# A change to a kernel

A Trainium2 kernel in raw Bass. Each change is traced through the code before it is run; then its result is given, and at the end why.

## The inputs

From the reference program:

~~~python
D_MODEL = 1024
BATCH = 1
SEQ = 256
DEPTH = 2
N_MIXERS = 4
D_FF = 2816
MEM_LEN = 256
X_HEADS = 4
X_HEAD_DIM = 128
X_WIDTH = X_HEADS * X_HEAD_DIM
POOL_WINDOWS = (2, 4, 8, 16)
POOL_GROUPS = len(POOL_WINDOWS)
POOL_GROUP_DIM = D_MODEL // POOL_GROUPS
DIFF_HEAD_DIM = 64
DIFF_HEADS = D_MODEL // (2 * DIFF_HEAD_DIM)
DIFF_QK = DIFF_HEADS * 2 * DIFF_HEAD_DIM
DIFF_V = DIFF_HEADS * 2 * DIFF_HEAD_DIM
Q_BLOCK = 128
MLSTM_HEADS = 4
MLSTM_HEAD_DIM = D_MODEL // MLSTM_HEADS
MLSTM_CONV = 4
MLSTM_CHUNK = 64
GLA_HEADS = 4
GLA_KEY_DIM = D_MODEL // 2 // GLA_HEADS
GLA_VALUE_DIM = D_MODEL // GLA_HEADS
GLA_GATE_RANK = 16
GLA_TAU = 16.0
GLA_CHUNK = 64
NORM_EPS = 1e-6
SUBLN_EPS = 1e-5
POOL_IN = D_MODEL + X_WIDTH
DIFF_IN = 2 * DIFF_QK + DIFF_V + X_WIDTH
MLSTM_IN = 4 * D_MODEL + 2 * MLSTM_HEADS + X_WIDTH
GLA_IN = 2 * GLA_HEADS * GLA_KEY_DIM + 2 * D_MODEL + GLA_GATE_RANK + X_WIDTH
MIX_OUT = D_MODEL + X_WIDTH
DEPTH_2 = 1
HEAD_DIM = 64
MOBA_HEADS = 8
def setup_inputs(seed=0):
    out = dict(first_inputs(seed))
    for name, value in second_inputs(seed + 1).items():
        if name != "x":
            out[name + "_2"] = value
    return out
def setup_inputs(seed=0):
    import zlib
    import numpy as np
    out = dict(_drawn_inputs(seed))
    spreads = {}
    factors = {'mem_norm_g': 6.435,
     'b_ada_2': 3.271,
     'norm_attn_2': 6.142,
     'norm_ffn_2': 6.134,
     'norm_final_2': 2.776}
    for name, (base, spread) in spreads.items():
        noise = np.random.default_rng([zlib.crc32(name.encode()), seed]).standard_normal(out[name].shape)
        drawn = base * np.exp(spread * noise) if base else spread * noise
        out[name] = __import__('jax').numpy.asarray(drawn.astype(out[name].dtype))
    for name, factor in factors.items():
        out[name] = (out[name] * factor).astype(out[name].dtype)
    return out
~~~

## The kernel

This version passes the check below. Parts that the changes do not touch are left out, as marked.

~~~python
import math
import concourse.bass as bass
from concourse import mybir
from contextlib import ExitStack
F32 = mybir.dt.float32
F32R = mybir.dt.float32r
I32 = mybir.dt.int32
U32 = mybir.dt.uint32
ALU = mybir.AluOpType
ACT = mybir.ActivationFunctionType
AX = mybir.AxisListType
D = 1024
T = 256
KT = D // 128
# ... lines 15 to 27 left out
def program(nc, a, out):
    ctx = ExitStack()
    stage_a = ExitStack()
    def sb(name, shape, dt=F32, where=None):
        return (where or ctx).enter_context(nc.sbuf_tensor(name, shape, dt))
    def sem(name):
        return ctx.enter_context(nc.semaphore(name))
    xT = sb("xT", [128, KT, T])
    ident = sb("ident", [128, 128])
    ones = sb("ones", [128, 128])
    cols = sb("cols", [128, 104])
    modc = sb("modc", [128, 48])
# ... lines 40 to 45 stand in the diff
    lam = sb("lam", [128, 384])
    st = sb("st", [128, 32])
    M = sb("M", [128, 3072 + 8704])
    WR = sb("WR", [128, 2, 4096], F32, stage_a)
    WH = sb("WH", [128, 2, 2048], F32R, stage_a)
    WL = sb("WL", [128, 2, 2048], F32R, stage_a)
    hTh = sb("hTh", [128, KT, T], F32R, stage_a)
    hTl = sb("hTl", [128, KT, T], F32R, stage_a)
    actH = sb("actH", [128, FT, T], F32R, stage_a)
    actL = sb("actL", [128, FT, T], F32R, stage_a)
# ... lines 56 to 81 left out
    P = PA + [PX[:, i // 2, (i % 2) * 512:(i % 2) * 512 + 512] for i in range(4)]
# ... lines 83 to 85 left out
    def view(at, *shape):
        n = math.prod(shape)
        v = M[:, at:at + n]
        if len(shape) == 1:
            return v
        names = "abcd"[:len(shape)]
        return v.rearrange(f"p ({' '.join(names)}) -> p {' '.join(names)}",
                           **dict(zip(names[1:], shape[1:])))
    NT = view(0, KT, T)
# ... lines 95 to 99 left out
    MX = 3072
# ... lines 101 to 117 left out
    otok = view(MX, 8, 2, 128)
# ... lines 119 to 121 left out
    hQ, hK, hV = view(MX, 8, T), view(MX + 2048, 8, T), view(MX + 4096, 2, 1024)
    W2 = 128 + T
    iQ, iK = view(MX + 6144, 2, T), view(MX + 6656, T)
    pen = view(MX + 6912, W2)
    LBP = view(0, 2, 2, W2)
    PTP = view(2 * 2 * W2, 2, 2 * W2)
# ... lines 128 to 134 stand in the diff
    v16, i16, i16f = (view(at, 16, 16) for at in (2048, 2304, 2560))
    i16 = i16.bitcast(U32)
    gs, pos = view(2816, 8, 16), view(2944, 8, 16).bitcast(U32)
    pQ = view(MX, 4, 2, T)
    cand = view(0, 8, 16, 16)
    diag = view(MX + 7168, 2, NG, 128)
    tmpf = view(MX + 2048, D)
    skT = view(MX + 4096, 16, 128)
# ... lines 143 to 150 left out
    skin = view(MX + 6144, 16, 128)
# ... lines 152 to 155 left out
    eidx = view(MX + 8192, 256).bitcast(I32)
    gate = view(MX + 8448, 2, 8, 16)
    gatec = view(MX + 8448, 256)
    G_NORM, G_MEM, G_POOL, G_ATT, G_FFN, G_C, G_FIN, G_DIFF = 0, 48, 56, 64, 72, 80, 88, 96
    names = """x_landed mem_landed rows_landed rel_spread rel_landed rel_stored iden_ready const_ready x_tr x_in mem_tr mem_in
        cols_tr cols_ready silc_ready hi_ready lo_ready half_used bank_free sq_ready ss_ready std_ready
        hn_ready hh_ready hl_ready sil_ready act_hi act_lo x_ready dve_chain pool_chain ada_landed ada_sum
        ada_done mod_ready gmod_ready lam_landed lam_ready lam_exp neglam_ready inv_ready pad_ready pooled_ready pool_hi pool_lo
        group_done mix_hi mix_lo score_done logits_ready neg_max exp_done rsum_ready prob_ready
        diffp_ready tr_done pt_ready o_done o_hi o_ready bias_ready dist_ready osq_ready oss_ready ostd_ready
# ... lines 166 to 172 stand in the diff
    v_landed = [sem(f"v_landed{i}") for i in range(4)]
    last_landed = [sem(f"last_landed{i}") for i in range(NG)]
    b_landed = [sem("b_landed0"), sem("b_landed1")]
# ... lines 176 to 178 left out
    def raw(slot, kind, h):
        r = WR[:, slot, :]
        if kind == "cols":
# ... lines 182 to 201 left out
    phases = {}
# ... lines 203 to 207 left out
        phases[name] = dict(U=state["U"], C=c0, n=n, nc=len(chunks) - c0)
        state["U"] += n
    def cols_phase(name, w, starts, index=False):
        def add():
# ... lines 212 to 260 left out
    X_AFTER = {n: 4 * (i + 1) for i, n in enumerate(
        ["input", "down00", "pool_out", "down01", "down10", "diff_out", "down11", "final", "out2"])}
    ATT = dict(mem0=0, mem1=4, diff=8, moba=16, dsa=24)
    NORMS = dict(up00=(0, G_NORM, 0), mem=(1, G_MEM, 1), pool_in=(2, G_NORM + 8, 2), up01=(3, G_NORM + 16, 3),
# ... lines 265 to 276 left out
    HN = dict(mem=0, in2=1, wq=2)
    LAM_INIT = 0.8 - 0.6 * math.exp(-0.3 * 1)
    diff_posted = {o: phases["diff_in"]["E"] + j + 1 for j, o in enumerate(DIFF_ORDER)}
    def heads_of(kind):
        if kind in ("mem0", "mem1"):
            l = int(kind[3])
            xq = xq1 if l else xq0
            return [dict(a=ATT[kind] + h, qk=[(xq[:, h], memK[:, l, h])], v=lambda s, h=h: memV[:, l, s, h * 128:h * 128 + 128],
                         scale=128.0 ** -0.5, base=4 * l, rows=(0, 128), tile=8 + h, diff=False) for h in range(4)]
# ... lines 286 to 330 left out
    def _(sp):
# ... lines 332 to 339 left out
        for r, at, src, n in loads:
# ... lines 341 to 382 left out
    def _(pool):
        chain = Chain(pool, S["pool_chain"])
# ... lines 385 to 404 left out
        base = chain.n
# ... lines 406 to 441 left out
        chain.n = base + 12 * 4
        for t, cols_of_t in enumerate(PAIR_SUM):
# ... lines 444 to 446 left out
            chain(nc.gpsimd.affine_select(out=dist[:, cols_of_t], in_=dist[:, cols_of_t], compare_op=ALU.is_ge, fill=-NEG,
                                          base=128 * t, pattern=keys, channel_multiplier=1))
# ... lines 449 to 484 left out
        def gather_u(n):
# ... lines 486 to 489 left out
            if n == EARLY:
                pool.wait_ge(S["half_used"], len(half_of))
# ... lines 492 to 504 left out
    def _(pe):
        mm = nc.tensor.matmul
        def product(o, wh, wl, xh, xl, first, last, skip=False):
# ... lines 508 to 510 left out
        def cols_half(U, u, E, e, wait_bank=True, pieces=None, between=None, name=None):
# ... lines 512 to 518 left out
            for i, (b, k) in enumerate(order):
                if i == KT and between:
                    between()
                if pieces is not None and i % 4 == 0:
                    pe.wait_ge(S["hl_ready"], 4 * pieces + k // 2 + 1)
# ... lines 524 to 526 left out
            last.then_inc(S["half_used"], 1)
        def values_half(U, E, name=None):
# ... lines 529 to 539 left out
            last.then_inc(S["half_used"], 1)
        def rows_half(U, kt0, first, last_half):
# ... lines 542 to 547 left out
            if last_half:
                for d in range(KT):
                    for kk in range(2):
                        last = one(kk, d)
                    if d % 2 and d < KT - 1:
                        last.then_inc(S["update_done"], 1)
# ... lines 554 to 557 left out
            last.then_inc(S["half_used"], 1)
        def ada(name, h):
# ... lines 560 to 563 left out
            if i == 8:
                pe.wait_ge(S["rcol_ready"], 1)
            if i:
                pe.wait_ge(S["mod_ready"], i)
            bank = P[2] if name == "diff_in" else P[7]
            if name.startswith("down"):
                pe.wait_ge(S["bank_free"], phases["up" + name[4:]]["E"] + FT)
# ... lines 571 to 585 stand in the diff
            n, _, m = NORMS[name]
            U, E = phases[name]["U"], phases[name]["E"]
            def statistics():
                if n:
                    pe.wait_ge(S["std_ready"], n)
                pe.wait_ge(S["sqs_ready"], m + 1)
                mm(stat_bank(name)[:, 0:T], ones[:], NT[:, 0], start=True, stop=True).then_inc(S["ss_ready"], 1)
# ... lines 593 to 613 left out
        def attention(units, dense):
# ... lines 615 to 643 left out
                        last = nc.tensor.transpose(P[x["base"] + 2][:, s * T + t * 128:s * T + t * 128 + 128],
                                                   LB[:, a % 2, t, s * 128:s * 128 + 128], ident[:])
                last.then_inc(S["tr_done"], 1)
            def weighted(x):
# ... lines 648 to 651 left out
                if x["diff"]:
# ... lines 653 to 657 left out
                    mm(P[7][:, 128:256], pt[:, 256:384], v[:, 1], start=False, stop=True).then_inc(S["o_done"], 1)
# ... lines 659 to 695 left out
        def mem_transposes():
# ... lines 697 to 699 left out
            pe.wait_ge(S["std_ready"], 1)
            rows_to_columns(memin, "mem_tr")
        def mem_statistics(v):
            if v == 4:
                pe.wait_ge(S["std_ready"], 1)
                pe.wait_ge(S["sqs_ready"], NORMS["mem"][2] + 1)
                pe.wait_ge(S["bank_free"], phases["up00"]["E"] + FT)
                mm(P[6][:, 0:T], ones[:], NT[:, 0], start=True, stop=True).then_inc(S["ss_ready"], 1)
# ... lines 708 to 727 left out
        for g in range(4):
# ... lines 729 to 736 left out
            last.then_inc(S["group_done" if g % 2 == 0 else "half_used"], 1)
# ... lines 738 to 746 left out
        pe.wait_ge(S["rstd_made"], NORMS["diff_in"][2])
        for t in range(2):
            last = nc.tensor.transpose(P[2][:, t * 128:t * 128 + 128], rstd[:, t * 128:t * 128 + 128], ident[:])
        last.then_inc(S["rcol_tr"], 1)
# ... lines 751 to 776 left out
        out_half(2)
        subnorm(1)
        for v in range(3, 6):
# ... lines 780 to 793 stand in the diff
        u, o = U % 2, P[bank0("in2") + E % 2]
        pe.wait_ge(S["lo_ready"], U + 1)
        pe.wait_ge(S["bank_free"], E - 1)
        for k in range(KT):
            c = k * 256
            product(o[:, 0:T], WH[:, u, c:c + 128], WL[:, u, c:c + 128], hTh[:, k], hTl[:, k], k == 0, k == KT - 1)
# ... lines 800 to 807 left out
        last.then_inc(S["half_used"], 1)
        half("in2", 2)
        pe.wait_ge(S["ik_sq"], 1)
        mm(P[6][:, 0:T], ones[:], relu2[:, 0], start=True, stop=True).then_inc(S["ik_ss"], 1)
# ... lines 812 to 841 left out
        def pair_weighted(i):
# ... lines 843 to 845 left out
            for c in range(2):
                r, h = slice(64 * c, 64 * c + 64), 2 * i + c
                mm(P[7][r, T:2 * T], hV[:, 0, h * 64:h * 64 + 64], PTP[:, a % 2, c * T:c * T + T], start=True, stop=False,
                   skip_group_check=True)
# ... lines 850 to 856 left out
        for i in range(PAIRS + 1):
# ... lines 858 to 864 left out
                if OUT2_SLOTS[i] == 0:
                    pe.wait_ge(S["bank_free"], p["E"] + 14)
                out2_half(OUT2_SLOTS[i])
# ... lines 868 to 886 stand in the diff
                pe.wait_ge(S["sk_ready"], 4)
                pe.wait_ge(S["htok_ready"], 2)
            pe.wait_ge(S["bank_free"], p["E"] + j + 1)
            if j >= 2:
                pe.wait_ge(S["s_ready"], j - 1)
            for t in range(2):
                for b in range(2):
                    last = mm(P[2 + j % 2][:, t * 256 + b * 128:t * 256 + b * 128 + 128], pQ[:, j % 4, b, t * 128:t * 128 + 128],
# ... lines 895 to 909 left out
        def rows_of_x(t):
            if t:
                pe.wait_ge(S["xtok_ready"], 2)
            for q in range(2):
                for k in range(4):
                    last = nc.tensor.transpose(P[4 + q][:, k * 128:k * 128 + 128],
                                               xT[:, 4 * q + k, t * 128:t * 128 + 128], ident[:])
                last.then_inc(S["xtok_tr"], 1)
        for j in range(8):
# ... lines 919 to 924 stand in the diff
                experts(j - 4)
        subkey_scores(7)
# ... lines 927 to 944 left out
    def _(act):
        copy = ACT.Copy
        def split(U):
            if U >= len(half_of):
                return
            c, h = half_of[U]
            kind = chunks[c][0]
            if U >= 2:
                act.wait_ge(S["half_used"], U - 1)
            act.wait_ge(raw_landed[c % 2], slot_loads[c])
            if kind == "group":
                nc.scalar.activation(WH[:, U % 2, 0:1024], WR[:, c % 2, h * 1024:h * 1024 + 1024], copy).then_inc(S["hi_ready"], 1)
            else:
                nc.scalar.activation(split_view(WH, U % 2, kind), raw(c % 2, kind, h), copy).then_inc(S["hi_ready"], 1)
        def split_loop(U, r, par):
            c, h = half_of[U]
# ... lines 961 to 981 stand in the diff
            for q in range(4):
                act.wait_ge(S["x_ready"], base + q + 1)
                for k in (2 * q, 2 * q + 1):
                    last = nc.scalar.activation(xh[:, k], xT[:, k], copy, scale=cols[:, gain + k:gain + k + 1])
                last.then_inc(S["hh_ready"], 1)
# ... lines 987 to 989 left out
            for q in range(4):
                nc.scalar.activation(NT[:, 2 * q:2 * q + 2], xT[:, 2 * q:2 * q + 2], ACT.Square).then_inc(S["sq_ready"], 1)
        def late_std(name):
            n = NORMS[name][0]
            act.wait_ge(S["ss_ready"], n + 1)
            nc.scalar.activation(rstd[:], stat_bank(name)[:, 0:T], ACT.Sqrt, bias=eps[:, 0:1], scale=1.0 / D)\
                .then_inc(S["std_ready"], 1)
        def gate_silu(E, s, j):
            act.wait_ge(S["bank_free"], E + 1)
            if j >= 2:
                act.wait_ge(S["prod_ready"], s - 1)
            nc.scalar.activation(SIL[:, j % 2], GUP[:, j % 2, 0], ACT.Silu).then_inc(S["sil_ready"], 1)
        def hi_act(s, j, tile):
            act.wait_ge(S["prod_ready"], s)
            nc.scalar.activation(tile, PRD[:, j % 2], copy).then_inc(S["act_hi"], 1)
        def ffn(i, f, base, first=None, between=None):
# ... lines 1006 to 1010 left out
            def step(j):
# ... lines 1012 to 1099 left out
        def mem_norm(v):
            if v == -1:
                for q in range(4):
                    act.wait_ge(S["mem_tr"], q + 1)
                    nc.scalar.activation(memT[:, 2 * q:2 * q + 2].rearrange("p a b -> p (a b)"), P[q][:], copy).then_inc(S["mem_in"], 1)
            if v == 0:
                act.wait_ge(S["prod_ready"], FT)
                for q in range(4):
                    act.wait_ge(S["mem_in"], q + 1)
                    nc.scalar.activation(NT[:, 2 * q:2 * q + 2], memT[:, 2 * q:2 * q + 2], ACT.Square).then_inc(S["sq_ready"], 1)
            if v == 4:
                late_std("mem")
            if v == 6:
                act.wait_ge(S["half_used"], phases["down00"]["U"])
                for q in range(4):
                    act.wait_ge(S["hn_ready"], 4 * HN["mem"] + q + 1)
                    nc.scalar.activation(hTh[:, 2 * q:2 * q + 2], NT[:, 2 * q:2 * q + 2], copy).then_inc(S["hh_ready"], 1)
        ffn(0, 0, 0, silu_c, mem_norm)
        act.wait_ge(S["hl_ready"], 8)
# ... lines 1119 to 1129 left out
        act.wait_ge(S["half_used"], p["U"] + 6)
        for g in range(4):
            act.wait_ge(S["pooled_ready"], g + 1)
            nc.scalar.activation(hTh[:, 2 * g:2 * g + 2], ptmp[:, 2 * g:2 * g + 2], copy).then_inc(S["pool_hi"], 1)
# ... lines 1134 to 1137 left out
        for j in range(2):
            for g in (2 * j, 2 * j + 1):
# ... lines 1140 to 1142 left out
                nc.scalar.activation(actH[:, 2 * g:2 * g + 2], ptmp[:, 2 * g:2 * g + 2], copy).then_inc(S["mix_hi"], 1)
# ... lines 1144 to 1149 left out
        nc.scalar.activation(small[:, 2:4], small[:, 0:2], ACT.Exp).then_inc(S["lam_exp"], 1)
# ... lines 1151 to 1178 left out
        p = phases["diff_out"]
        split(p["U"] + 4)
        subnorm_hi(1)
# ... lines 1182 to 1201 stand in the diff
        act.wait_ge(S["bank_free"], p["E"] + 2)
        nc.scalar.activation(relu2[:, 0], ikraw[:, 0:T], ACT.Square).then_inc(S["ik_sq"], 1)
        split(p["U"] + 4)
        act.wait_ge(S["ik_ss"], 1)
        nc.scalar.activation(rstd[:], P[6][:, 0:T], ACT.Sqrt, bias=eps[:, 0:1], scale=1.0 / 128).then_inc(S["ik_std"], 1)
# ... lines 1207 to 1230 left out
        def pair_pt(i):
# ... lines 1232 to 1234 left out
            nc.scalar.activation(PTP[:, a % 2], PXF[:, 1024:1024 + 2 * W2], copy).then_inc(S["pt_ready"], 1)
        def pair_result(i):
            act.wait_ge(S["o_done"], ATT["moba"] + i + 1)
            nc.scalar.activation(actH[:, i], P[7][:, T:2 * T], copy).then_inc(S["o_hi"], 1)
        pair_exps(0)
        for i in range(PAIRS + 1):
# ... lines 1241 to 1248 left out
            if i in OUT2_SLOTS:
                split(phases["out2"]["U"] + OUT2_SLOTS[i] + 2)
            if i < PAIRS:
                pair_pt(i)
        split(phases["out2"]["U"] + 5)
        act.wait_ge(S["x_ready"], X_AFTER["out2"])
        act.dma_start(skin, a["peer_subkeys_2"][0].rearrange("h q n d -> n (h q) d")).then_inc(S["sk_landed"], 16)
        def peer_tiles():
# ... lines 1257 to 1263 stand in the diff
        p = phases["wq"]
        def scores_out(j):
            act.wait_ge(S["sk_scores"], j + 1)
            for t in range(2):
                last = nc.scalar.activation(sks[t][:, 2 * j:2 * j + 2].rearrange("p a b -> p (a b)"),
                                            P[2 + j % 2][:, t * 256:t * 256 + 256], copy)
# ... lines 1270 to 1286 left out
        def rows_out(t):
            for q in range(2):
                act.wait_ge(S["xtok_tr"], 2 * t + q + 1)
                nc.scalar.activation(xtok[:, t, q * 512:q * 512 + 512], P[4 + q][:], copy).then_inc(S["xtok_ready"], 1)
# ... lines 1291 to 1310 left out
        for q in range(2):
            nc.scalar.activation(P[4 + q][:], htok1[:, q * 512:q * 512 + 512], copy).then_inc(S["htok_moved"], 1)
        def variance(t):
            act.wait_ge(S["xf_ready"], t + 1)
            nc.scalar.activation(tmpf, xtok[:, t], ACT.Square, accum_out=small[:, 44 + t:45 + t]).then_inc(S["fss_ready"], 1)
            act.wait_ge(S["fss_ready"], t + 1)
            nc.scalar.activation(small[:, 46 + t:47 + t], small[:, 44 + t:45 + t], ACT.Sqrt, bias=eps[:, 0:1], scale=1.0 / D)\
                .then_inc(S["fstd_ready"], 1)
# ... lines 1319 to 1329 left out
    def _(dve):
        chain = Chain(dve, S["dve_chain"])
        tt, ts, stt = nc.vector.tensor_tensor, nc.vector.tensor_scalar, nc.vector.scalar_tensor_tensor
        def split(U):
            if U >= len(half_of):
                return
            c, h = half_of[U]
            kind = chunks[c][0]
            dve.wait_ge(S["hi_ready"], U + 1)
            if kind == "group":
                tt(WL[:, U % 2, 0:1024], WR[:, c % 2, h * 1024:h * 1024 + 1024], WH[:, U % 2, 0:1024].bitcast(F32), ALU.subtract)\
                    .then_inc(S["lo_ready"], 1)
            else:
                tt(split_view(WL, U % 2, kind), raw(c % 2, kind, h), split_view(WH, U % 2, kind).bitcast(F32), ALU.subtract)\
                    .then_inc(S["lo_ready"], 1)
        def split_loop(U, r):
            c, h = half_of[U]
# ... lines 1347 to 1377 stand in the diff
            _, gain, m = NORMS[name]
            xh, xl = operands(name)
            dve.wait_ge(S["hh_ready"], 4 * m + q + 1)
            for k in (2 * q, 2 * q + 1):
                last = stt(xl[:, k], xT[:, k], cols[:, gain + k:gain + k + 1], xh[:, k].bitcast(F32), ALU.mult, ALU.subtract)
            last.then_inc(S["hl_ready"], 1)
        def late_rstd(name):
            dve.wait_ge(S["std_ready"], NORMS[name][0] + 1)
            nc.vector.reciprocal(rstd[:], rstd[:]).then_inc(S["rstd_made"], 1)
            dve.wait_ge(S["rstd_made"], max(NORMS[name][2], 1))
        def post_scaled(U, E, dst, bank=4):
            dve.wait_ge(S["half_used"], U + 1)
            tt(dst, P[bank + E % 2][:].rearrange("p (a b) -> p a b", a=2), rstd[:].unsqueeze(1).broadcast_to([128, 2, T]), ALU.mult)\
                .then_inc(S["bank_free"], 1)
        def post_values(U, E, dst, bank=4):
            dve.wait_ge(S["half_used"], U + 1)
# ... lines 1394 to 1396 left out
        def post_copy(U, E, dst, bank=4):
            dve.wait_ge(S["half_used"], U + 1)
            nc.vector.tensor_copy(dst, P[bank + E % 2][:].rearrange("p (a b) -> p a b", a=2)).then_inc(S["bank_free"], 1)
        def ada(name, h):
            i = ADA.get((name, h))
            if i is not None:
                dve.wait_ge(S["ada_done"], i + 1)
                tt(modc[:, 4 * i:4 * i + 4], P[2 if name == "diff_in" else 7][:, 0:4], badac[:, 4 * i:4 * i + 4], ALU.add).then_inc(S["mod_ready"], 1)
        def sum_squares(name):
            dve.wait_ge(S["sq_ready"], 4 * NORMS[name][0] + 4)
            chain(tt(NT[:, 0:4], NT[:, 0:4], NT[:, 4:8], ALU.add))
            chain(tt(NT[:, 0:2], NT[:, 0:2], NT[:, 2:4], ALU.add))
            tt(NT[:, 0], NT[:, 0], NT[:, 1], ALU.add).then_inc(S["sqs_ready"], 1)
        updates = []
        def add_update(U, gain, after=None):
            n = 3 * len(updates)
            updates.append(U)
            for q in range(4):
                if q < 3:
                    dve.wait_ge(S["update_done"], n + q + 1)
                else:
                    dve.wait_ge(S["half_used"], U)
# ... lines 1419 to 1424 left out
                last.then_inc(S["x_ready"], 1)
# ... lines 1426 to 1434 left out
        def ffn(i, f, after=None, between=None):
            p = phases[f"up{i}{f}"]
            U, E, s0 = p["U"], p["E"], FT * (2 * i + f)
            def normalised(u, e, s, j):
                dve.wait_ge(S["half_used"], u + 1)
                if j >= 2:
                    dve.wait_ge(S["sil_ready"], s - 1)
                    dve.wait_ge(S["prod_ready"], s - 1)
                tt(GUP[:, j % 2], P[4 + (E + j) % 4][:].rearrange("p (a b) -> p a b", a=2),
                   rstd[:].unsqueeze(1).broadcast_to([128, 2, T]), ALU.mult).then_inc(S["bank_free"], 1)
            def product(e, s, j):
# ... lines 1446 to 1449 left out
                tt(PRD[:, j % 2], SIL[:, j % 2], GUP[:, j % 2, 1], ALU.mult).then_inc(S["prod_ready"], 1)
            def lo_act(s, j, lo, hitile):
                dve.wait_ge(S["act_hi"], s + 1)
                tt(lo, PRD[:, j % 2], hitile.bitcast(F32), ALU.subtract).then_inc(S["act_lo"], 1)
            def step(j):
# ... lines 1455 to 1536 left out
        def attention(units, dense):
# ... lines 1538 to 1557 left out
            def rsums(x):
                a = x["a"]
                dve.wait_ge(S["exp_done"], a + 1)
                if x["diff"]:
                    h = x["head"]
                    sums, inverse = (st[:, rb(a) + n:rb(a) + n + 4].rearrange("p (t c) -> p t c", c=2) for n in (4, 8))
# ... lines 1564 to 1594 left out
            nc.vector.tensor_copy(xT[:, 2 * q:2 * q + 2].rearrange("p a b -> p (a b)"), P[q][:]).then_inc(S["x_ready"], 1)
# ... lines 1596 to 1611 left out
        def mem_norm(v):
            if v == 1:
                sum_squares("mem")
            if v == 5:
                dve.wait_ge(S["std_ready"], NORMS["mem"][0] + 1)
                chain(nc.vector.reciprocal(rstd[:], rstd[:]))
                for k in range(KT):
                    last = stt(NT[:, k], memT[:, k], cols[:, G_MEM + k:G_MEM + k + 1], rstd[:], ALU.mult, ALU.mult)
                    if k % 2:
                        last.then_inc(S["hn_ready"], 1)
            if v == 7:
                for q in range(4):
                    dve.wait_ge(S["hh_ready"], 4 * NORMS["mem"][2] + q + 1)
                    tt(hTl[:, 2 * q:2 * q + 2], NT[:, 2 * q:2 * q + 2], hTh[:, 2 * q:2 * q + 2].bitcast(F32), ALU.subtract)\
                        .then_inc(S["hl_ready"], 1)
# ... lines 1627 to 1641 left out
        def dense_pool(i):
# ... lines 1643 to 1648 left out
            src, w = uT[:, 2 * g:2 * g + 2], 1
            for s in range(g + 1):
                dst = wa if s % 2 == 0 else wb
                chain(tt(dst[:, :, 16:], src[:, :, 16:], src[:, :, 16 - w:PADW - w], ALU.add))
                src, w = dst, 2 * w
# ... lines 1654 to 1656 left out
            tt(pg, pg, uT[:, 2 * g:2 * g + 2, 16:], ALU.subtract).then_inc(S["pooled_ready"], 1)
# ... lines 1658 to 1666 left out
        for g in range(4):
            if g % 2:
                split(p["U"] + g // 2 + 2)
                dve.wait_ge(S["half_used"], p["U"] + g // 2 + 1)
            else:
                dve.wait_ge(S["group_done"], g // 2 + 1)
            for b in range(2):
                k = 2 * g + b
                last = ts(ptmp[:, k], P[4 + (p["E"] + g) % 2][:, b * T:b * T + T], cols[:, G_POOL + k:G_POOL + k + 1], None, ALU.mult)
# ... lines 1676 to 1680 left out
        for v in range(p["n"] - 1):
            if v < p["n"] - 2:
                split(p["U"] + v + 2)
# ... lines 1684 to 1689 stand in the diff
        nc.vector.tensor_reduce(small[:, 0:2], lamp, AX.X, ALU.add).then_inc(S["lam_ready"], 1)
        ffn(1, 0, "diff_in")
        dve.wait_ge(S["lam_exp"], 1)
        chain(tt(small[:, 4:5], small[:, 3:4], small[:, 2:3], ALU.subtract))
        chain(ts(small[:, 5:6], small[:, 4:5], -LAM_INIT, None, ALU.add))
        chain(ts(cols[:, 97:98], cols[:, G_DIFF:G_DIFF + 1], 1.0 - LAM_INIT, None, ALU.mult))
        p = phases["diff_in"]
        def half_diff(j):
# ... lines 1698 to 1701 left out
            if j == 4:
                dve.wait_ge(S["rcol_tr"], 1)
                for t in range(2):
                    last = nc.vector.tensor_copy(rcol[:, t:t + 1], P[2][:, t * 128:t * 128 + 1])
                last.then_inc(S["rcol_ready"], 1)
                dve.wait_ge(S["rcol_ready"], 1)
# ... lines 1708 to 1711 left out
        def subnorm_scale(b):
# ... lines 1713 to 1717 left out
            tt(o, o, s.unsqueeze(2).broadcast_to([128, 8, 128]), ALU.mult).then_inc(S["on_ready"], 1)
        def subnorm_lo(b):
            for r, bank in enumerate(SUB_BANKS[b]):
                h = 4 * b + 2 * r
                dve.wait_ge(S["on_hi"], h // 2 + 1)
                stt(actL[:, h:h + 2].rearrange("p a b -> p (a b)"), P[bank][:], cols[:, 97:98],
                    actH[:, h:h + 2].rearrange("p a b -> p (a b)").bitcast(F32), ALU.mult, ALU.subtract).then_inc(S["on_lo"], 1)
# ... lines 1725 to 1736 left out
        p = phases["diff_out"]
        split(p["U"] + 4)
        subnorm_lo(1)
# ... lines 1740 to 1769 stand in the diff
        def half_in2(j):
            p = phases["in2"]
            split(p["U"] + j + 2)
# ... lines 1773 to 1776 left out
        dve.wait_ge(S["half_used"], p["U"] + 2)
# ... lines 1778 to 1782 left out
        tt(iK, ikraw[:, 0:T], rstd[:], ALU.mult).then_inc(S["ik_ready"], 1)
# ... lines 1784 to 1797 left out
        def topk(i):
# ... lines 1799 to 1807 left out
            if i == TOPK // 8 - 1:
                for t in range(2):
                    ts(pen[:, PAIR_SUM[t]], work[:, t, seen[t]], TAKEN / 2, NEG, ALU.is_gt, ALU.mult).then_inc(S["pen_ready"], 1)
# ... lines 1811 to 1824 left out
        def pair_sums(i):
            a = ATT["moba"] + i
            dve.wait_ge(S["exp_done"], a + 1)
            nc.vector.reciprocal(st[:, rb(a) + 8:rb(a) + 12], st[:, rb(a) + 4:rb(a) + 8]).then_inc(S["rsum_ready"], 1)
        def pair_result(i):
            dve.wait_ge(S["o_hi"], 8 + i + 1)
            tt(actL[:, i], P[7][:, T:2 * T], actH[:, i].bitcast(F32), ALU.subtract).then_inc(S["o_ready"], 1)
        pair_logits(0)
        for i in range(PAIRS + 1):
# ... lines 1834 to 1842 left out
            for j in IN2_SLOTS.get(i, []):
                half_in2(j)
            if i in OUT2_SLOTS and OUT2_SLOTS[i] < 2:
# ... lines 1846 to 1852 stand in the diff
            dve.wait_ge(u_landed[ring(n)], r * (16 * NG) + turn(n) * 16 * NG)
            if n >= 2:
                dve.wait_ge(S["gelu_ready"], r * 4 + (n - 1))
            for i in range(NG):
                last = nc.vector.tensor_tensor_reduce(out=u[:, i], in0=u[:, i], in1=HTOK[n // GROUPS], scale=1.0, scalar=0.0,
                                                      op0=ALU.mult, op1=ALU.add, accum_out=dots[:, g, i:i + 1])
# ... lines 1859 to 1863 left out
            tt(coef8[:, g], gel8[:, g], gt, ALU.mult).then_inc(S["coef_ready"], 1)
        for j in range(p["n"]):
# ... lines 1866 to 1875 left out
            if j == 2:
                dve.wait_ge(S["htok_tr"], 2)
# ... lines 1878 to 1890 left out
        def add_experts(t):
            dve.wait_ge(S["v_used"], t * GROUPS + GROUPS)
            if t:
                dve.wait_ge(S["fss_ready"], 1)
# ... lines 1895 to 1897 left out
            tt(xtok[:, t], xtok[:, t], tmpf, ALU.add).then_inc(S["xf_ready"], 1)
        def finish(t):
            dve.wait_ge(S["fstd_ready"], t + 1)
            chain(nc.vector.reciprocal(small[:, 48 + t:49 + t], small[:, 46 + t:47 + t]))
            stt(xtok[:, t], xtok[:, t], small[:, 48 + t:49 + t], gfin, ALU.mult, ALU.mult).then_inc(S["y_ready"], 1)
# ... lines 1903 to 1941 left out
~~~

## The check

Each version is built for the chip and then run in the instruction-level simulator with its race detector on. The run must end, and the outputs must be finite and agree with the reference within bounds. A version can fail by a data race, a semaphore race, a deadlock, NaN or inf, wrong values, a read of memory that it has not written, or a refusal by the build. The simulator fills memory that was never written with NaN and refuses most reads of bytes that still belong to an earlier tile.

## Change 1, to the kernel above

~~~diff
--- before.py
+++ after.py
@@ -40,6 +40,7 @@
     badac = sb("badac", [128, 48])
     silc = sb("silc", [128, KT])
     eps = sb("eps", [128, 4])
+    gg = sb("gg", [128, KT, 2])
     gmod = sb("gmod", [128, 2 * KT])
     rstd = sb("rstd", [128, T])
     small = sb("small", [128, 64])
@@ -128,7 +129,9 @@
     bias2 = memV[:].rearrange("p a b c -> p (a b c)")[:, 512:2048].rearrange("p (a b c) -> p a b c", a=2, b=2)
     iw = small[:, 32:40].rearrange("p (a b) -> p a b", a=2)
     score, work, relu2 = memK[:, 0, 0:2], memK[:, 0, 2:4], memK[:, 1]
-    NT2, rstd2 = view(MX, KT, T), view(MX + 2048, T)
+    bdiag = view(MX, 4, 128)
+    hfull = view(MX + 2048, KT, T)
+    sv = small[:, 50:56]
     rcol = small[:, 40:42]
     ikraw = memV[:, 0, 0]
     sks = [view(0, 16, 128), view(MX + 2048, 16, 128)]
@@ -166,7 +169,7 @@
         on_ready on_hi on_lo ik_sq ik_ss ik_std ik_ready idx_products idx_relu idx_summed masked_ready iota_ready pen_ready bias_landed
         sk_landed sk_tr sk_ready htok_tr htok_ready htok_moved xtok_tr xtok_ready sk_scores s_ready gdiff_ready gexp_ready gate_ready
         index_ready dots_ready gelu_ready coef_ready diag_ready v_used g2_diag g2_tr g2_ready gfin_landed
-        update_done sqs_ready rstd_made prod_ready rcol_tr rcol_ready m2_ready xf_ready fss_ready fstd_ready y_ready stored peer_free""".split()
+        update_done sqs_ready rstd_made prod_ready rcol_tr rcol_ready m2_ready xf_ready fss_ready fstd_ready y_ready stored peer_free sv_ready bc_diag bc_ready hf_ready""".split()
     S = {n: sem(n) for n in names}
     raw_landed = [sem("raw_landed0"), sem("raw_landed1")]
     u_landed = [sem(f"u_landed{i}") for i in range(4)]
@@ -571,15 +574,21 @@
             for j in range(4):
                 last = mm(bank[:, j:j + 1], adaS[:, i % 2, j * 128:j * 128 + 128], ones[:, 0:1], start=True, stop=True)
             last.then_inc(S["ada_done"], 1)
-        def norm(name):
+        def token_sums(name, width):
             n = NORMS[name][0]
-            if n:
-                pe.wait_ge(S["std_ready"], n)
+            pe.wait_ge(S["std_ready"], n)
             for q in range(4):
                 pe.wait_ge(S["sq_ready"], 4 * n + q + 1)
                 for k in (2 * q, 2 * q + 1):
-                    last = mm(P[6][:, 0:T], ones[:], NT[:, k], start=(k == 0), stop=(k == KT - 1))
-            last.then_inc(S["ss_ready"], 1)
+                    for t in range(2):
+                        last = mm(P[6][:, t * width:t * width + width], NT[:, k, t * 128:t * 128 + 128], gg[:, k, 0:width],
+                                  start=k == 0 and t == 0, stop=k == KT - 1, skip_group_check=True)
+            last.then_inc(S["ss_ready"], width)
+        def spread(bank, j, n):
+            pe.wait_ge(S["bc_diag"], n)
+            for t in range(2):
+                last = mm(bank[:, t * 128:t * 128 + 128], ones[:], bdiag[:, j + t], start=True, stop=True)
+            last.then_inc(S["bc_ready"], 1)
         def split_ready(name):
             pe.wait_ge(S["hl_ready"], 4 * (NORMS[name][2] + 1))
         def first_halves(name):
@@ -780,14 +789,9 @@
             out_half(v)
         ffn(1, 1)
         pe.wait_ge(S["mod_ready"], 12)
-        pe.wait_ge(S["std_ready"], NORMS["final"][0])
-        for q in range(4):
-            for i, (b, squares) in enumerate(((6, NT), (7, NT2))):
-                pe.wait_ge(S["sq_ready"], 4 * NORMS["final"][0] + 2 * q + i + 1)
-                for k in (2 * q, 2 * q + 1):
-                    last = mm(P[b][:, 0:T], ones[:], squares[:, k], start=(k == 0), stop=(k == KT - 1))
-                if q == 3:
-                    last.then_inc(S["ss_ready"], 1)
+        token_sums("final", 2)
+        spread(P[7], 2, 1)
+        spread(P[6], 0, 2)
         p = phases["in2"]
         cols_half(p["U"], p["U"] % 2, p["E"], p["E"] % 2, pieces=NORMS["in2"][2], name="in2")
         U, E = p["U"] + 1, p["E"] + 1
@@ -868,19 +872,25 @@
             if i < PAIRS:
                 pair_transposes(i)
         out2_half(3)
-        norm("wq")
+        token_sums("wq", 1)
         pe.wait_ge(S["sk_landed"], 16)
-        for q, b in enumerate((4, 5, 7, 0)):
+        for q, b in enumerate((4, 5)):
             for k in range(4):
                 last = nc.tensor.transpose(P[b][:, k * 128:k * 128 + 128], skin[:, 4 * q + k], ident[:])
             last.then_inc(S["sk_tr"], 1)
-        pe.wait_ge(S["hn_ready"], 4 * 3)
-        pe.wait_ge(S["sk_ready"], 3)
-        for n, b in enumerate((6, 7, 1, 2)):
+        spread(P[6], 0, 3)
+        for q, b in ((2, 7), (3, 0)):
             for k in range(4):
-                last = nc.tensor.transpose(P[b][:, k * 128:k * 128 + 128],
-                                           NT[:, 4 * (n % 2) + k, (n // 2) * 128:(n // 2) * 128 + 128], ident[:])
-            last.then_inc(S["htok_tr"], 1)
+                last = nc.tensor.transpose(P[b][:, k * 128:k * 128 + 128], skin[:, 4 * q + k], ident[:])
+            last.then_inc(S["sk_tr"], 1)
+        def rows_of_h():
+            pe.wait_ge(S["hf_ready"], 1)
+            pe.wait_ge(S["sk_ready"], 3)
+            for n, b in enumerate((6, 7, 1, 2)):
+                for k in range(4):
+                    last = nc.tensor.transpose(P[b][:, k * 128:k * 128 + 128],
+                                               hfull[:, 4 * (n % 2) + k, (n // 2) * 128:(n // 2) * 128 + 128], ident[:])
+                last.then_inc(S["htok_tr"], 1)
         p = phases["wq"]
         def subkey_scores(j):
             if j == 0:
@@ -919,6 +929,8 @@
             U, E = p["U"] + j, p["E"] + j
             cols_half(U, U % 2, E, E % 2, pieces=None if j else NORMS["wq"][2],
                       between=(lambda: subkey_scores(0)) if j == 1 else None)
+            if j == 0:
+                rows_of_h()
             if j > 1:
                 subkey_scores(j - 1)
             if j >= 4:
@@ -961,21 +973,21 @@
             act.wait_ge(S["half_used"], r * 4 + (U - 1))
             act.wait_ge(raw_landed[c % 2], r * 32 + slot_loads[c])
             nc.scalar.activation(split_view(WH, U % 2, "pair"), raw(c % 2, "pair", h), copy).then_inc(S["hi_ready"], 1)
-        def norm(name, src, ready, base, between=None):
-            n, _, m = NORMS[name]
+        def squares(src, ready, base):
             for q in range(4):
                 act.wait_ge(S[ready], base + q + 1)
                 nc.scalar.activation(NT[:, 2 * q:2 * q + 2], src[:, 2 * q:2 * q + 2], ACT.Square).then_inc(S["sq_ready"], 1)
-            act.wait_ge(S["ss_ready"], n + 1)
-            nc.scalar.activation(rstd[:], P[6][:, 0:T], ACT.Sqrt, bias=eps[:, 0:1], scale=1.0 / D).then_inc(S["std_ready"], 1)
-            if m is None:
-                return
-            if between:
-                between()
-            act.wait_ge(S["half_used"], phases[name]["U"])
+        def diagonals(js, n):
+            act.wait_ge(S["sv_ready"], n)
+            for j, s in js:
+                last = nc.scalar.activation(bdiag[:, j], ident[:], copy, scale=sv[:, s:s + 1])
+            last.then_inc(S["bc_diag"], 1)
+        def high(name, shift):
             for q in range(4):
                 act.wait_ge(S["hn_ready"], 4 * HN[name] + q + 1)
-                nc.scalar.activation(hTh[:, 2 * q:2 * q + 2], NT[:, 2 * q:2 * q + 2], copy).then_inc(S["hh_ready"], 1)
+                for k in (2 * q, 2 * q + 1):
+                    last = nc.scalar.activation(hTh[:, k], NT[:, k], ACT.Identity, bias=shift(k), scale=1.0)
+                last.then_inc(S["hh_ready"], 1)
         def late_norm(name, base):
             n, gain, m = NORMS[name]
             xh = operands(name)[0]
@@ -1182,20 +1194,13 @@
         split(p["U"] + 5)
         split(p["U"] + 6)
         ffn(1, 1, X_AFTER["diff_out"] - 4)
-        for q in range(4):
-            act.wait_ge(S["x_ready"], X_AFTER["down11"] - 4 + q + 1)
-            nc.scalar.activation(NT[:, 2 * q:2 * q + 2], xT[:, 2 * q:2 * q + 2], ACT.Square).then_inc(S["sq_ready"], 1)
-            for k in (2 * q, 2 * q + 1):
-                last = nc.scalar.activation(NT2[:, k], xT[:, k], ACT.Square, scale=cols[:, G_FIN + k:G_FIN + k + 1])
-            last.then_inc(S["sq_ready"], 1)
-        late_std("final")
+        squares(xT, "x_ready", X_AFTER["down11"] - 4)
+        nc.scalar.activation(small[:, 60:61], eps[:, 0:1], ACT.Sqrt)
         act.wait_ge(S["m2_ready"], 1)
-        nc.scalar.activation(rstd2, rstd2, ACT.Sqrt, bias=eps[:, 0:1], scale=1.0 / D).then_inc(S["std_ready"], 1)
-        for q in range(4):
-            act.wait_ge(S["hn_ready"], 4 * HN["in2"] + q + 1)
-            for k in (2 * q, 2 * q + 1):
-                last = nc.scalar.activation(hTh[:, k], NT[:, k], ACT.Identity, bias=modc[:, k:k + 1], scale=1.0)
-            last.then_inc(S["hh_ready"], 1)
+        nc.scalar.activation(sv[:, 0:4], sv[:, 0:4], ACT.Sqrt, scale=1.0 / D).then_inc(S["std_ready"], 2)
+        diagonals(((2, 2), (3, 3)), 1)
+        diagonals(((0, 0), (1, 1)), 1)
+        high("in2", lambda k: modc[:, k:k + 1])
         p = phases["in2"]
         split(p["U"] + 2)
         split(p["U"] + 3)
@@ -1257,7 +1262,15 @@
             for q, b in enumerate((4, 5, 7, 0)):
                 act.wait_ge(S["sk_tr"], q + 1)
                 nc.scalar.activation(skT[:, 4 * q:4 * q + 4].rearrange("p a b -> p (a b)"), P[b][:], copy).then_inc(S["sk_ready"], 1)
-        norm("wq", xT, "x_ready", X_AFTER["out2"] - 4, peer_tiles)
+        squares(xT, "x_ready", X_AFTER["out2"] - 4)
+        act.wait_ge(S["ss_ready"], NORMS["wq"][0] + 1)
+        nc.scalar.activation(sv[:, 4:6], P[6][:, 0:2], ACT.Sqrt, bias=eps[:, 0:1], scale=1.0 / D).then_inc(S["std_ready"], 1)
+        diagonals(((0, 4), (1, 5)), 2)
+        peer_tiles()
+        high("wq", lambda k: modc[:, 24 + k:25 + k])
+        for k in range(KT):
+            last = nc.scalar.activation(hfull[:, k], NT[:, k], ACT.Identity, bias=modc[:, 24 + k:25 + k], scale=1.0)
+        last.then_inc(S["hf_ready"], 1)
         for n, b in enumerate((1, 2)):
             act.wait_ge(S["htok_tr"], n + 3)
             nc.scalar.activation(htok1[:, n * 512:n * 512 + 512], P[b][:], copy).then_inc(S["htok_ready"], 1)
@@ -1347,31 +1360,16 @@
             dve.wait_ge(S["hi_ready"], r * 4 + (U + 1))
             tt(split_view(WL, U % 2, "pair"), raw(c % 2, "pair", h), split_view(WH, U % 2, "pair").bitcast(F32), ALU.subtract)\
                 .then_inc(S["lo_ready"], 1)
-        def norm(name, src, gain, shift=None):
-            n, _, m = NORMS[name]
-            dve.wait_ge(S["std_ready"], n + 1)
-            chain(nc.vector.reciprocal(rstd[:], rstd[:]))
-            step = []
-            for q in range(5):
-                for k in (2 * q, 2 * q + 1):
-                    if q < 4:
-                        last = stt(NT[:, k], src[:, k], gain(k), rstd[:], ALU.mult, ALU.mult)
-                if q < 4:
-                    if shift is None:
-                        last.then_inc(S["hn_ready"], 1)
-                    else:
-                        last.then_inc(S["dve_chain"], 1)
-                        chain.n += 1
-                        step.append(chain.n)
-                if shift is not None and q:
-                    dve.wait_ge(S["dve_chain"], step[q - 1])
-                    for k in (2 * q - 2, 2 * q - 1):
-                        last = ts(NT[:, k], NT[:, k], shift(k), None, ALU.add)
+        def normed(name, gain, shift, spread_over):
+            for k in range(KT):
+                last = stt(NT[:, k], xT[:, k], gain(k), spread_over[:, 0:T], ALU.mult, ALU.mult)
+                if k % 2:
                     last.then_inc(S["hn_ready"], 1)
             for q in range(4):
-                dve.wait_ge(S["hh_ready"], 4 * m + q + 1)
-                tt(hTl[:, 2 * q:2 * q + 2], NT[:, 2 * q:2 * q + 2], hTh[:, 2 * q:2 * q + 2].bitcast(F32), ALU.subtract)\
-                    .then_inc(S["hl_ready"], 1)
+                dve.wait_ge(S["hh_ready"], 4 * NORMS[name][2] + q + 1)
+                for k in (2 * q, 2 * q + 1):
+                    last = stt(hTl[:, k], NT[:, k], shift(k), hTh[:, k].bitcast(F32), ALU.add, ALU.subtract)
+                last.then_inc(S["hl_ready"], 1)
         def col(at):
             return lambda k: cols[:, at + k:at + k + 1]
         def late_lo(name, q):
@@ -1684,6 +1682,8 @@
             ada("pool_out", v)
         add_update(p["U"] + p["n"], 1.0, "up01")
         ffn(0, 1, "up10")
+        nc.vector.tensor_copy(gg[:, :, 0], ones[:, 0:KT])
+        tt(gg[:, :, 1], cols[:, G_FIN:G_FIN + KT], cols[:, G_FIN:G_FIN + KT], ALU.mult)
         dve.wait_ge(S["lam_landed"], 16)
         lw = lamw.rearrange("p (a b) n -> p a b n", a=2)
         chain(tt(lamp, lw[:, :, 0], lw[:, :, 1], ALU.mult))
@@ -1740,30 +1740,22 @@
         split(p["U"] + 5)
         add_update(p["U"] + p["n"], 1.0, "up11")
         ffn(1, 1)
-        dve.wait_ge(S["std_ready"], NORMS["final"][0] + 1)
-        chain(nc.vector.reciprocal(rstd[:], rstd[:]))
-        dve.wait_ge(S["ss_ready"], NORMS["in2"][0] + 1)
-        chain(tt(rstd2, P[7][:, 0:T], rstd[:], ALU.mult))
-        tt(rstd2, rstd2, rstd[:], ALU.mult).then_inc(S["m2_ready"], 1)
         dve.wait_ge(S["mod_ready"], 12)
         for j, (g, sc) in enumerate(((G_ATT, 8), (G_FFN, 32))):
             last = stt(gmod[:, 8 * j:8 * j + 8], modc[:, sc:sc + 8], 1.0, cols[:, g:g + 8], ALU.add, ALU.mult)
         chain(last)
         chain(tt(gmod[:, 0:KT], gmod[:, 0:KT], cols[:, G_FIN:G_FIN + KT], ALU.mult))
+        dve.wait_ge(S["ss_ready"], NORMS["in2"][0] + 1)
+        sums = P[6][:, 0:4].rearrange("p (t c) -> p t c", c=2)
+        chain(ts(sv[:, 0:2], sums[:, :, 0], 1e-6 * D, None, ALU.add))
+        stt(sv[:, 2:4], sv[:, 0:2], 1e-6, sums[:, :, 1], ALU.mult, ALU.add).then_inc(S["m2_ready"], 1)
         dve.wait_ge(S["std_ready"], NORMS["in2"][0] + 1)
-        chain(nc.vector.reciprocal(rstd2, rstd2))
-        chain(tt(rstd2, rstd2, rstd[:], ALU.mult))
+        nc.vector.reciprocal(sv[:, 0:4], sv[:, 0:4]).then_inc(S["sv_ready"], 1)
+        dve.wait_ge(S["bc_ready"], 1)
+        normed("in2", lambda k: gmod[:, k:k + 1], lambda k: modc[:, k:k + 1], P[7])
+        dve.wait_ge(S["bc_ready"], 2)
         for k in range(KT):
-            last = stt(NT[:, k], xT[:, k], gmod[:, k:k + 1], rstd2, ALU.mult, ALU.mult)
-            if k % 2:
-                last.then_inc(S["hn_ready"], 1)
-        for q in range(4):
-            dve.wait_ge(S["hh_ready"], 4 * NORMS["in2"][2] + q + 1)
-            for k in (2 * q, 2 * q + 1):
-                last = stt(hTl[:, k], NT[:, k], modc[:, k:k + 1], hTh[:, k].bitcast(F32), ALU.add, ALU.subtract)
-            last.then_inc(S["hl_ready"], 1)
-        for k in range(KT):
-            last = stt(xT[:, k], xT[:, k], cols[:, G_FIN + k:G_FIN + k + 1], rstd[:], ALU.mult, ALU.mult)
+            last = stt(xT[:, k], xT[:, k], cols[:, G_FIN + k:G_FIN + k + 1], P[6][:, 0:T], ALU.mult, ALU.mult)
             if k % 2:
                 last.then_inc(S["x_ready"], 1)
         p = phases["in2"]
@@ -1846,7 +1838,10 @@
                 split(phases["out2"]["U"] + OUT2_SLOTS[i] + 2)
         p = phases["out2"]
         add_update(p["U"] + p["n"], lambda k: modc[:, 16 + k:17 + k])
-        norm("wq", xT, lambda k: gmod[:, 8 + k:9 + k], lambda k: modc[:, 24 + k:25 + k])
+        dve.wait_ge(S["std_ready"], NORMS["wq"][0] + 1)
+        nc.vector.reciprocal(sv[:, 4:6], sv[:, 4:6]).then_inc(S["sv_ready"], 1)
+        dve.wait_ge(S["bc_ready"], 3)
+        normed("wq", lambda k: gmod[:, 8 + k:9 + k], lambda k: modc[:, 24 + k:25 + k], P[6])
         p = phases["wq"]
         def experts(n, r=0):
             g, u = n % 2, rows_u(n)
~~~

### Trace

1. Hunks in order.
- Allocation: `gg` [128, 8, 2] F32, 64 bytes per partition.
- Views: `NT2`, `rstd2` go; `bdiag` at MX..MX+512, `hfull` at MX+2048..MX+4096, `sv = small[:, 50:56]`.
- Names: `sv_ready bc_diag bc_ready hf_ready` added.
- PE helpers: `norm` becomes `token_sums` (P[6], `sq_ready`, `ss_ready`) and `spread` (`bc_diag`, `bc_ready`).
- PE final: eight square waits on P[6]/P[7] become `token_sums("final", 2)` and two spreads.
- PE wq: `token_sums("wq", 1)`, subkey transposes split around `spread(P[6], 0, 3)`, `rows_of_h`.
- ACT helpers: `norm` becomes `squares`, `diagonals`, `high`.
- ACT final: four squares instead of eight; one Sqrt on `sv`, `std_ready` by 2.
- ACT wq: the squares, Sqrt, diagonals, `hfull`.
- DVE: `norm` becomes `normed`; `gg` is filled after `ffn(0, 1, "up10")`; the final and wq blocks are rewritten around `sv`.

2. `gg`: who writes it before PE reads it? DVE does `tensor_copy(gg[:, :, 0], ones[:, 0:KT])` and `tt(gg[:, :, 1], ...)` with no increment. PE first reads it after `sq_ready` for final, which ACT raises after `x_ready` of down11, which DVE raises in a much later `add_update`. The Trainium skill gives VectorE a strict FIFO queue, and `mod_ready` 12 is a further wait in `pe.wait_ge(S["mod_ready"], 12)`. Each column is written once, so the read is closed by the `x_ready`/`sq_ready` path.

3. `token_sums` in PSUM: at width 2, t=0 writes columns 0:2 and t=1 writes 2:4 of P[6]. Only k=0, t=0 has `start`. Does t=1 add to stale data? The Trainium skill's PSUM page says the first matmul clears the bits of the whole bank over the quadrants written; t=1 therefore finds clear bits and overwrites, then k=1..7 accumulate. The output at [token, c] is the sum over partitions of NT times `gg`, which is the token's sum of squares, plain and weighted by the gain squared. This closes.

4. Final arithmetic. DVE waits `ss_ready` for in2 and makes sv[0:2] = s1 + 1e-6·D, chained, then sv[2:4] = 1e-6·sv[0:2] + s2. ACT waits `m2_ready` 1 and takes Sqrt with scale 1/D, giving sqrt(v1) and sqrt(s2/D + eps·v1). DVE inverts them after `std_ready`. The combined norm 1/(sqrt(v1)·sqrt(s2/(D·v1) + eps)) equals the second reciprocal. Each `stt` reads at most one tensor input from PSUM, the limit for VectorE. Values close.

5. Spreads for final. ACT `diagonals(((2, 2), (3, 3)), 1)` raises `bc_diag` to 1, then the second call raises it to 2; PE waits 1 for P[7] and 2 for P[6]. P[6] still held the sums: could the spread overwrite them early? `bc_diag` 2 follows `sv_ready` 1, which follows both DVE reads of `sums`. `ones.T @ diag` places token value m in every row of column m. DVE waits `bc_ready` 1 before P[7] and 2 before P[6]. Closed.

6. `ss_ready` and `std_ready` counts. Call final's first NORMS entry n. The old code raised `ss_ready` twice in final (P[6], P[7]) and DVE waited `NORMS["in2"][0] + 1` for the second, so in2's entry is n+1. The new matmul adds `width` = 2 once, and ACT adds 2 to `std_ready` once; both totals are kept. The Trainium skill's overview says compute semaphores increment by 1, while no printed builder line refuses a 2. This stays a small doubt about the build.

7. `sq_ready`. Old final: four `NT` squares and four `NT2` squares, each half raising it, so 8 increments; PE waited `4 * NORMS["final"][0] + 2 * q + i + 1`, that is 4n+1 to 4n+8. New final: `squares(xT, "x_ready", ...)` raises it once for each of four q, so it ends at 4n+4. PE's new final waits are 4n+1 to 4n+4, which it meets. No increment by 2 has been used here, unlike step 6.

8. What is wq's entry? The NORMS lines for it are left out, and the diff does not alter them. The old ACT wait `act.wait_ge(S["ss_ready"], n + 1)` for wq had to need a third increment beyond n+2: with entry n+1 it would have been met already by final's second sum, leaving the Sqrt of P[6] unordered. With entry n+3 it would have needed an increment that does not exist. So wq's entry is n+2. The old square counts agree: 4n+8 before wq, then 4(n+2)+1 to 4(n+2)+4.

9. Does the new wq meet its waits? ACT's `squares(xT, "x_ready", X_AFTER["out2"] - 4)` raises `sq_ready` from 4n+4 to 4n+8. PE's `token_sums("wq", 1)` runs `pe.wait_ge(S["sq_ready"], 4 * n + q + 1)` with that function's n equal to n+2 here: at q=0 it needs 4n+9. The maximum is 4n+8. With n=7 as an example: 36 are available and 37 are asked.

10. Could some other increment supply the missing four? The printed raisers are `late_norm`'s squares, `mem_norm` v=0 and `squares`. In the range between final and wq the indexer's square raises `ik_sq`, not `sq_ready`. A surplus before final would have let the old final waits pass before their squares, so the base there is 4n exactly. No printed line in the changed code compensates: `std_ready` and `ss_ready` got a step of 2, `sq_ready` did not.

11. Who hangs? PE stops at q=0 in `token_sums("wq", 1)`, so `ss_ready` never reaches n+3. ACT stops at `act.wait_ge(S["ss_ready"], NORMS["wq"][0] + 1)`. DVE stops at `dve.wait_ge(S["std_ready"], NORMS["wq"][0] + 1)`. Nothing behind these can run.

12. Remaining places. `bdiag` is rewritten for wq after final's spreads were consumed: `sv_ready` 2 follows DVE's `bc_ready` 2. `high("wq", ...)` drops the `half_used` wait, but `hn_ready` follows `bc_ready` 3, raised by PE after its earlier matmuls. `small[:, 60:61]` is a dummy output with no printed reader. `hfull` ends at MX+4096 where `skT` begins, and `rows_of_h` waits `hf_ready`. None of these fails ahead of step 9.

13. Weighing. The step 9 count fails on every schedule: four square increments were removed with `NT2`, while the wq wait still counts two norms' worth. No earlier race was found; the doubt over increments of 2 is only possible. The forecast is a hang of PE, ACT and DVE at the start of the wq norm.

Verdict before the run: it deadlocks (chance of passing: 4 in 100).

### Result

The version deadlocked.

~~~text
DeadlockException: Deadlock detected!
simulate(): machine quiescent with 64 timeline(s) still parked — deadlock:
  core 0 I-1132: parked on SemWait { wait: SyncWait { sync_type: semaphore, id: 192, ant_name: Some("index_ready"), wait_mode: sem_ge_imm, wait_value: Some(1), wait_reg: None }, receive_overhead_ns: 8 }
  core 0 I-12466: parked on SemWait { wait: SyncWait { sync_type: semaphore, id: 120, ant_name: Some("ss_ready"), wait_mode: sem_ge_imm, wait_value: Some(10), wait_reg: None }, receive_overhead_ns: 8 }
  core 0 I-14835: parked on SemWait { wait: SyncWait { sync_type: semaphore, id: 121, ant_name: Some("std_ready"), wait_mode: sem_ge_imm, wait_value: Some(10), wait_reg: None }, receive_overhead_ns: 7 }
[cut]
~~~

## Trying a fix

Step 9 found it. `ss_ready` 10 and `std_ready` 10 are ACT's and DVE's wq waits, so wq's entry is 9: PE asks `sq_ready` 37 and gets at most 36. PE's own line is cut. A repair can use a squares base separate from the norm index.

~~~diff
--- before.py
+++ after.py
@@ -575,9 +575,9 @@
                 last = mm(bank[:, j:j + 1], adaS[:, i % 2, j * 128:j * 128 + 128], ones[:, 0:1], start=True, stop=True)
             last.then_inc(S["ada_done"], 1)
-        def token_sums(name, width):
+        def token_sums(name, width, squared):
             n = NORMS[name][0]
             pe.wait_ge(S["std_ready"], n)
             for q in range(4):
-                pe.wait_ge(S["sq_ready"], 4 * n + q + 1)
+                pe.wait_ge(S["sq_ready"], 4 * squared + q + 1)
                 for k in (2 * q, 2 * q + 1):
                     for t in range(2):
@@ -790,5 +790,5 @@
         ffn(1, 1)
         pe.wait_ge(S["mod_ready"], 12)
-        token_sums("final", 2)
+        token_sums("final", 2, NORMS["final"][0])
         spread(P[7], 2, 1)
         spread(P[6], 0, 2)
@@ -873,5 +873,5 @@
                 pair_transposes(i)
         out2_half(3)
-        token_sums("wq", 1)
+        token_sums("wq", 1, NORMS["final"][0] + 1)
         pe.wait_ge(S["sk_landed"], 16)
         for q, b in enumerate((4, 5)):
~~~

With final's entry 7, its waits stay 29 to 32 and wq's become 33 to 36, each met only by its own square. `ss_ready` and `std_ready` already reach 9 by the steps of 2, and wq lifts them to 10. No memory is added. The risk is a fault behind the hang: `rows_of_h` now runs after the first wq half, and the left-out bank choices and the new tiles' neighbours cannot be checked. A pass is the likelier end. Chance of passing: 80 in 100.

The patched version passed the check.

The pass confirms that `sq_ready` alone blocked the wq norm, and that `rows_of_h` after the first half, the forecast's risk, raised nothing in the simulator; the patched version was not run on a chip. The patch cures the fault: each square keeps its own wait, no order is added, and no part of the change is given up. Raising `sq_ready` by 5 on final's last square would also restore the count (not tried).

## Why change 1 failed

A `wait_ge` above the total of all increments is never met; the rule comes from the code, not from timing. Before the change, final's eight raises of `sq_ready` covered two entries of the norm index, as its two raises of `ss_ready` did, so a wait of four times the entry fitted wq. A chip running the failing version would hang too (not run).

The trace in hindsight. The forecast of the trace was right. Steps 8 and 9 decided it, and the example entry 7 for final is the real one.

Step 7 miscounts with "four `NT` squares and four `NT2` squares": the `NT2` loop issued eight activations over k, with four increments. The total of 8 increments stands. Step 1's "four squares instead of eight" likewise counts increments; the old code issued twelve activations.

Step 8 inferred wq's entry because the NORMS line is left out; the result bears it out. Step 10's base of 4n also leaned on unseen lines, and the pass of the patched version supports it. Step 6's doubt about increments of 2 is settled for the build and simulator: the patched version keeps them.

To carry over. When a change alters how often, or by how much, a counting semaphore is raised, recompute every later absolute wait on that semaphore, including waits derived from an index table that still counts the old raises.
